# A change to a kernel

A Trainium2 kernel in Tile. Each change is traced through the code before it is run; then its result is given, and at the end why.

## The inputs

From the reference program:

~~~python
D_MODEL = 2048
BATCH = 1
SEQ = 256
DEPTH = 2
NSA_HEADS = 8
NSA_KV_HEADS = 2
NSA_HEAD_DIM = 64
NSA_GROUP = NSA_HEADS // NSA_KV_HEADS
NSA_WIDTH = NSA_HEADS * NSA_HEAD_DIM
NSA_KV_WIDTH = NSA_KV_HEADS * NSA_HEAD_DIM
CMP_LEN = 32
CMP_STRIDE = 16
CMP_HIDDEN = 256
SLC_BLOCK = 64
SLC_TOPK = 16
WINDOW = 512
Q_BLOCK = 128
ROPE_THETA = 500000.0
ROPE_DIMS = NSA_HEAD_DIM // 4
S5_WIDTH = 512
S5_GROUP_CH = 16
S5_GROUPS = S5_WIDTH // S5_GROUP_CH
S5_STATE = 64
GDN_HEADS = 8
GDN_HEAD_DIM = 128
GDN_WIDTH = GDN_HEADS * GDN_HEAD_DIM
GDN_CONV = 4
GDN_CHUNK = 64
MIX_WIDTH = NSA_WIDTH + S5_WIDTH + GDN_WIDTH
D_FF = 5504
FFN_CONV = 3
EPS = 1e-6
NEG_BIG = -1e30
IN_SPLITS = (NSA_WIDTH,) + (NSA_KV_WIDTH,) * 6 + (3 * NSA_HEADS, S5_WIDTH, 3 * GDN_WIDTH, GDN_WIDTH, GDN_HEADS, GDN_HEADS)
IN_COLS = sum(IN_SPLITS)
kernel_name = 'hymba_nsa_s5_gdn_convffn'
~~~

The reference program's inputs, by name, type and shape:

~~~text
x: float32 [1, 256, 2048]
attn_norm: float32 [2, 2048]
w_in: float32 [2, 2048, 5928]
nsa_q_norm: float32 [2, 64]
nsa_kc_norm: float32 [2, 64]
nsa_ks_norm: float32 [2, 64]
nsa_kw_norm: float32 [2, 64]
cmp_pe: float32 [2, 32, 64]
cmp_k_w1: float32 [2, 32, 64, 256]
cmp_k_w2: float32 [2, 256, 64]
cmp_v_w1: float32 [2, 32, 64, 256]
cmp_v_w2: float32 [2, 256, 64]
nsa_out_norm: float32 [2, 512]
s5_lam_re: float32 [2, 32, 64]
s5_lam_im: float32 [2, 32, 64]
s5_log_dt: float32 [2, 32]
s5_b_re: float32 [2, 32, 64, 16]
s5_b_im: float32 [2, 32, 64, 16]
s5_c_re: float32 [2, 32, 16, 64]
s5_c_im: float32 [2, 32, 16, 64]
s5_d: float32 [2, 512]
s5_w_glu: float32 [2, 512, 512]
s5_out_norm: float32 [2, 512]
gdn_conv: float32 [2, 4, 3072]
gdn_a_log: float32 [2, 8]
gdn_dt_bias: float32 [2, 8]
gdn_norm: float32 [2, 128]
w_out: float32 [2, 2048, 2048]
ffn_norm: float32 [2, 2048]
ffn_w_in: float32 [2, 2048, 11008]
ffn_conv: float32 [2, 3, 11008]
ffn_conv_b: float32 [2, 11008]
ffn_w_out: float32 [2, 5504, 2048]
~~~

## The kernel

This version passes the check below. Parts that the changes do not touch are left out, as marked.

~~~python
import numpy as np
import concourse.bass as bass
import concourse.tile as tile
from concourse import mybir
F32 = mybir.dt.float32
F32R = mybir.dt.float32r
BF16 = mybir.dt.bfloat16
AF = mybir.ActivationFunctionType
OP = mybir.AluOpType
AX = mybir.AxisListType
PSUM = bass.MemoryType.PSUM
DEPTH = 2
D = 2048
T = 256
KT = D // 128
FF = 5504
NF = FF // 128
EPS = 1e-6
# ... lines 19 to 24 left out
BASE = 16
LEVELS = (32, 64, 128)
C_Q, C_KC, C_VC, C_KS, C_VS, C_KW, C_VW = 0, 512, 640, 768, 896, 1024, 1152
C_NG, C_U, C_QKV, C_Z, C_A, C_B = 1280, 1304, 1816, 4888, 5912, 5920
def _cut(kts, n):
# ... lines 30 to 32 left out
    out, at = [], 0
    for i in range(m):
        w = q + (i < r)
        out.append(kts[at:at + w])
        at += w
    return out
def _gemm_parts(kts):
    return _cut(kts, 8)
def _weights():
# ... lines 42 to 62 stand in the diff
                u.append((("wo", o, c, i), len(p) * 128))
    for hf, fs in enumerate(HALVES):
        for f in fs:
            for s in "gu":
                for i, p in enumerate(_gemm_parts(range(KT))):
                    u.append((("f" + s, f, i), len(p) * 128))
        for c in range(16):
            for i, p in enumerate(_gemm_parts(fs)):
                u.append((("fo", hf, c, i), len(p) * 128))
    off, at = {}, 0
    for k, n in u:
        off[k] = (at, n)
        at += 128 * n
    return off, at
def _pack_weights(inp, l, off, total):
    out = np.empty(total, np.float32)
    def put(key, a):
        o, n = off[key]
        out[o:o + 128 * n].reshape(128, n)[...] = a.reshape(128, n)
    w = inp["w_in"][l].reshape(KT, 128, -1).transpose(1, 0, 2)
    xs = np.r_[C_VS:C_VS + 128, C_VW:C_VW + 128, C_NG:C_NG + 24, C_A:C_A + 8, C_B:C_B + 8]
    for i, (a, b) in enumerate(XS_KT):
        put(("xs", i), w[:, a:b, xs])
    heads = np.arange(64)
    def cols(key, idx, src, kts):
        for i, p in enumerate(_gemm_parts(kts)):
            put(key + (i,), src[:, p[0]:p[-1] + 1, idx])
    r = np.arange(128)
    for nm, c in (("kc", C_KC), ("vc", C_VC), ("ks", C_KS), ("kw", C_KW)):
# ... lines 92 to 111 left out
    for o, ks in enumerate(OUT_KT):
# ... lines 113 to 123 left out
def _place(items):
    off, at = {}, 0
# ... lines 126 to 209 left out
def _s5_mats(inp, l):
    out = np.zeros((4, 2, 64, 16, 2, 16), np.float32)
    for i, nm in enumerate(("b_re", "b_im", "c_re", "c_im")):
# ... lines 213 to 218 left out
class _K:
# ... lines 220 to 230 left out
    def tap(self, name, src):
        if name in self.taps:
# ... lines 233 to 245 stand in the diff
        nc.vector.tensor_scalar(t, ps[:, 0:2], scale, eps, OP.mult, OP.add)
        r = self.small([2], "ts_r")
# ... lines 248 to 254 stand in the diff
    def split_to(self, hi, lo, src):
        self.nc.scalar.activation(out=hi, in_=src, func=AF.Copy)
        self.nc.vector.tensor_tensor(lo, src, hi.bitcast(F32), OP.subtract)
    def load(self, key):
        o, n = self.woff[key]
        w = self.ap[f"w{self.l}"]
        raw = self.wp.tile([128, 1024], F32, name="raw", tag="raw", bufs=3)
        self.nc.sync.dma_start(raw[:, :n], bass.AP(tensor=w.tensor, offset=o, ap=[[n, 128], [1, n]]))
        return raw, n
    def weight(self, key):
        raw, n = self.load(key)
        hi = self.wp.tile([128, 1024], F32R, name="whi", tag="whi")
        lo = self.wp.tile([128, 1024], F32R, name="wlo", tag="wlo")
        self.split_to(hi[:, :n], lo[:, :n], raw[:, :n])
        return hi, lo
    def product(self, key, kts, xh, xl):
        ps = self.psg.tile([128, 512], F32, name="gps", tag="g")[:, 0:256]
        parts = _gemm_parts(kts)
        n, i = len(list(kts)), 0
        for j, part in enumerate(parts):
            hi, lo = self.weight(key + (j,))
            for m, k in enumerate(part):
                h, o = hi[:, 128 * m:128 * m + 128], lo[:, 128 * m:128 * m + 128]
                self.mm(ps, h, xh[k], start=(i == 0), stop=False)
                self.mm(ps, h, xl[k], start=False, stop=False)
# ... lines 280 to 288 stand in the diff
                for t in range(2):
                    s = slice(128 * t, 128 * t + 128)
# ... lines 291 to 296 stand in the diff
        xh, xl = [], []
        for k in range(KT):
            h = self.xp.tile([128, T], F32R, name="xh", tag="xh")
            o = self.xp.tile([128, T], F32R, name="xl", tag="xl")
            nc.scalar.activation(out=h, in_=self.x[k], func=AF.Identity, scale=self.p(gain, k))
            nc.vector.scalar_tensor_tensor(o, self.x[k], self.p(gain, k), h.bitcast(F32), OP.mult, OP.subtract)
            xh.append(h)
            xl.append(o)
        return xh, xl
    def squares(self):
        return self.xp.tile([128, T], F32, name="acc", tag="acc", bufs=1)
    def add_square(self, acc, k):
        nc = self.nc
        if k == 0:
            nc.gpsimd.tensor_tensor(acc, self.x[0], self.x[0], OP.mult)
            return
# ... lines 313 to 318 stand in the diff
        R = self.xp.tile([128, T], F32, name="R", tag="R", bufs=1)
        self.nc.scalar.activation(out=R, in_=ps[:, 0:256], func=AF.Copy)
        return t, r, R
    def conv(self, ps, R, tap, n, bias, pool, name):
# ... lines 323 to 326 left out
        if bias is None:
            nc.scalar.activation(out=a, in_=p, func=AF.Identity, scale=tap(n - 1))
        else:
            nc.scalar.activation(out=a, in_=p, func=AF.Identity, scale=tap(n - 1), bias=bias)
# ... lines 331 to 333 left out
    def ffn(self, last):
        nc, tc = self.nc, self.tc
        xh, xl = self.xparts("fn")
        _, _, R = self.norm(self.acc)
        with tc.tile_pool(name="ffn", bufs=2, reuse_waits="tile") as fp, \
                tc.tile_pool(name="ffg", bufs=23, reuse_waits="tile") as gp:
            for hf, fs in enumerate(HALVES):
                gh, gl = {}, {}
                for f in fs:
                    out = []
                    for s, j in (("g", f), ("u", NF + f)):
                        ps = self.product(("f" + s, f), range(KT), xh, xl)
# ... lines 346 to 361 left out
    def out_proj(self, o, xh, xl):
        nc = self.nc
        if o:
            self.acc = self.squares()
        for c in range(16):
            ps = self.product(("wo", o, c), OUT_KT[o], xh, xl)
            nc.vector.tensor_tensor(self.x[c], ps, self.x[c], OP.add)
            if o:
                self.add_square(self.acc, c)
    def later(self, *fs):
        self.queue.extend(fs)
    def step(self, n=1):
        for _ in range(min(n, len(self.queue))):
            self.queue.pop(0)()
    def pool(self, name, bufs, side="left", **k):
        p = self.tc.tile_pool(name=name, bufs=bufs, side=side, reuse_waits="tile", **k)
# ... lines 378 to 380 left out
    def mixers(self, xh, xl, kept):
        nc, tc = self.nc, self.tc
        mx = self.mx
        self.queue = []
        self.er, self.r, self.R = self.norm(self.acc)
        self.og = mx.tile([128, 2, 1024], F32, name="og")
# ... lines 387 to 391 left out
        self.zr = mx.tile([128, 2], F32, name="zr")
# ... lines 393 to 409 stand in the diff
                self.step(per)
# ... lines 411 to 416 stand in the diff
        raw = {}
        for nm in ("kc", "vc", "ks", "kw"):
            ps = self.product((nm,), range(KT), xh, xl)
            raw[nm] = self.ns.tile([128, T], F32, name="nraw", tag="nraw", bufs=3)
# ... lines 421 to 439 stand in the diff
        for k in OUT_KT[0]:
            mh[k], ml[k] = part("xh"), part("xl")
# ... lines 442 to 448 stand in the diff
                                        self.og[:, a, 128 * (h + e):128 * (h + e) + 128], self.c("ident"))
            for e in range(2):
                self.split_to(mh[8 + h + e], ml[8 + h + e], pt[:, 256 * e:256 * e + 256])
        self.out_proj(0, mh, ml)
        for g in OUT_KT[1]:
            mh[g], ml[g] = part("xh"), part("xl")
# ... lines 455 to 459 left out
        self.tap("og", self.og)
        self.close(nsa)
    def small_columns(self, ps):
        nc = self.nc
        lg = self.small([2, 40], "lg")
        for a in range(2):
            r = self.r[:, a:a + 1]
            nc.scalar.activation(out=self.vns[:, a, :], in_=ps[a][:, 0:256], func=AF.Identity, scale=r)
            nc.vector.tensor_scalar(lg[:, a, :], ps[a][:, 256:296], r, None, OP.mult)
        th = self.small([2, 24], "th")
        nc.scalar.activation(out=th, in_=lg[:, :, 0:24], func=AF.Tanh, scale=0.5)
        nc.vector.tensor_scalar(self.gates, th, 0.5, 0.5, OP.mult, OP.add)
        tb = self.small([2, 8], "tb")
        nc.scalar.activation(out=tb, in_=lg[:, :, 32:40], func=AF.Tanh, scale=0.5)
# ... lines 474 to 498 left out
    def windows(self, nm, raw):
        nc = self.nc
        t2 = self.ns.tile([128, 2, T], F32, name="t2" + nm)
        for kv in range(2):
            src = raw[64 * kv:64 * kv + 64, :]
            nc.gpsimd.dma_start(t2[0:64, kv, 0:240], src[:, 0:240])
            nc.gpsimd.dma_start(t2[64:128, kv, 0:240], src[:, 16:256])
            nc.vector.tensor_copy(t2[:, kv, 240:256], self.p("pe"))
# ... lines 507 to 513 stand in the diff
                w, _ = self.load(("w1" + s, q))
                for i in range(4):
                    ii = 4 * q + i
                    self.mm(hp[0:32, 256 * j:256 * j + 256], t2[:, :, ii], w[:, 256 * i:256 * i + 256],
                            start=(ii == 0), stop=(ii == 15))
# ... lines 519 to 535 stand in the diff
                            start=(f == 0), stop=(f == 1))
            self.vcm = self.ns.tile([128, 128], F32, name="vcm")
            nc.vector.tensor_scalar(self.vcm[0:15, :], vp[0:15, 0:128], 0.5, None, OP.mult)
            kc = self.ns.tile([128, 16], F32, name="kcm")
# ... lines 540 to 557 stand in the diff
            nc.vector.tensor_tensor(self.kcm[:, 0:15], kc[:, 0:15], sq[:, 0:15], OP.add)
    def gelu2(self, out, src, pool, name, shape):
# ... lines 560 to 563 left out
        nc.scalar.activation(out=a, in_=src, func=AF.Square)
        nc.vector.tensor_scalar(a, a, 0.044715, 1.0, OP.mult, OP.add)
        nc.vector.tensor_tensor(a, a, x, OP.mult)
        nc.scalar.activation(out=a, in_=a, func=AF.Tanh, scale=float(np.sqrt(2.0 / np.pi)))
        flat = out if len(out.shape) == 2 else out.rearrange("p a b -> p (a b)")
        nc.vector.scalar_tensor_tensor(flat, a, 1.0, x, OP.add, OP.mult)
# ... lines 570 to 576 stand in the diff
            nc.vector.tensor_tensor(t, rp.rearrange("p (a t) -> p a t", a=2), bc(self.c("rs")), OP.mult)
            nc.gpsimd.tensor_tensor(x[:, j:j + 2, :], x[:, j:j + 2, :], bc(self.c("rc")), OP.mult)
            nc.vector.tensor_tensor(x[:, j:j + 2, :], x[:, j:j + 2, :], t, OP.add)
# ... lines 580 to 586 stand in the diff
            for a in range(2):
                self.mm(st[:, 4 * j + 2 * a:4 * j + 2 * a + 2], sq[:, 128 * a:128 * a + 128], self.c("blk2"))
        f = self.ns.tile([128, 2, 2, 2], F32, name="kf")
# ... lines 590 to 596 stand in the diff
                for kv in range(2):
                    self.mm(fp[64 * kv:64 * kv + 64, o:o + 128], f[:, j, a, kv:kv + 1].to_broadcast([128, 64]),
                            self.c("ident"))
        for j, (k, g) in enumerate(((ks, "gks"), (kw, "gkw"))):
            nc.vector.scalar_tensor_tensor(kk[:, j, :], k, self.p(g), fp[:, 256 * j:256 * j + 256], OP.mult, OP.mult)
        self.rope(kk, 2, self.ns)
# ... lines 603 to 606 left out
    def nsa_query(self, g, ps):
        nc = self.nc
# ... lines 609 to 615 stand in the diff
    def nsa_attend(self):
# ... lines 617 to 622 left out
        for a in range(2):
            v = lambda t: t[:, a].rearrange("p g k -> p (g k)")
# ... lines 625 to 631 stand in the diff
                for g in range(4):
                    self.mm(cs[kv][:, a, g, 0:15], self.qr[r, g, 128 * a:128 * a + 128], self.kcm[r, 0:15])
        pc = ns.tile([128, 2, 8, 15], F32, name="pc")
        for a in range(2):
# ... lines 636 to 639 left out
            for kv in range(2):
                nc.vector.tensor_tensor(w[:, 4 * kv:4 * kv + 4], cs[kv][:, a, :, 0:15],
                                        sc[:, a, :, kv:kv + 1].to_broadcast([128, 4, 15]), OP.mult)
            nc.vector.tensor_tensor(w, w, msk("cadd"), OP.add)
            m = self.small([8], "cm")
            nc.vector.tensor_reduce(m, w, AX.X, OP.max)
# ... lines 646 to 648 left out
            nc.vector.tensor_reduce(m, w, AX.X, OP.add)
# ... lines 650 to 656 left out
        for a in range(2):
            nk = 128 * (a + 1)
# ... lines 659 to 665 stand in the diff
                nc.scalar.activation(out=t[0:15, :], in_=ct[0:15, :], func=AF.Copy)
                cts.append(t)
            for r, t in zip(halves, cts):
                self.mm(O[r, :], self.vcm[0:15, r], t[0:15, :], start=True, stop=False)
# ... lines 670 to 676 stand in the diff
                            self.mnegb.rearrange("p (o k) -> p o k", o=1).to_broadcast([128, 2, 128]),
# ... lines 678 to 680 left out
                    nc.vector.tensor_reduce(mx, s, AX.X, OP.max)
                    nc.vector.tensor_scalar(mx, mx, scal, -1.0, OP.mult, OP.mult)
                    p = ns.tile([128, 2, T], F32, name="pp", tag="pp", bufs=8)
                    ls = self.small([2], "ls")
                    for b in range(2):
                        nc.scalar.activation(out=p[:, b, 0:nk], in_=s[:, b, :], func=AF.Exp, scale=scal,
# ... lines 687 to 693 left out
            for b in range(2):
# ... lines 695 to 701 stand in the diff
                        t = ns.tile([128, 512], F32, name="pt", tag="pt", bufs=3)
                        if kv:
                            nc.vector.tensor_copy(t, tp)
                        else:
                            nc.scalar.activation(out=t, in_=tp, func=AF.Copy)
                        pts.append(t)
                    for kv, r in enumerate(halves):
                        self.mm(O[r, :], self.vns[:, kt, 128 * b + 64 * kv:128 * b + 64 * kv + 64], pts[kv],
                                start=False, stop=(b == 1 and kt == a))
            sq = ns.tile([128, 512], F32, name="osq", tag="rt", bufs=2)
# ... lines 712 to 723 stand in the diff
            for g in range(4):
# ... lines 725 to 731 stand in the diff
        b_re, b_im = self.s5t(), self.s5t()
        self.cm = s5.tile([128, 2, 16, 32], F32, name="cm")
        nc.scalar.dma_start(b_re, src[:, 0])
        nc.scalar.dma_start(b_im, src[:, 1])
        nc.scalar.dma_start(self.cm, src[:, 2:4])
        c_im = self.cm[:, 1]
        b_re, b_im = [t.rearrange("p (q h) -> p q h", q=16) for t in (b_re, b_im)]
        st = lambda n: self.sm.tile([128, 16], F32, name="s5" + n, tag="s5" + n, bufs=1)
        tt, ts, stt = nc.vector.tensor_tensor, nc.vector.tensor_scalar, nc.vector.scalar_tensor_tensor
        lre, lim = self.p("lre"), self.p("lim")
        dt, mag, th = st("dt"), st("mag"), st("th")
# ... lines 743 to 746 left out
        k = st("k")
# ... lines 748 to 753 left out
        sn, cs, t = st("sn"), st("cs"), st("t")
        nc.scalar.activation(out=sn, in_=th, func=AF.Sin)
        nc.scalar.activation(out=t, in_=th, func=AF.Sin, scale=0.5)
        tt(t, t, t, OP.mult)
        ts(cs, t, -2.0, 1.0, OP.mult, OP.add)
        br, bi, den, nr, cr, ci = st("br"), st("bi"), st("den"), st("nr"), st("cr"), st("ci")
# ... lines 760 to 786 left out
        for j in range(2):
            pt = self.mps()
# ... lines 789 to 794 left out
        pw = [(st("pc0"), st("ps0")), (st("pc1"), st("ps1"))]
        nc.vector.memset(tb[:, 0, :, 0:1], 1.0)
        nc.vector.memset(tb[:, 1, :, 0:1], 0.0)
        pc, pq = cs, sn
        n = 1
        t2 = st("t2")
        while n < SCAN:
# ... lines 802 to 821 left out
            pc, pq = nc_, ns_
# ... lines 823 to 843 stand in the diff
        pr = 4 * ct + q
        r = slice(32 * q, 32 * q + 32)
        bu = self.mps()
        for j in range(2):
            self.mm(bu[:, 256 * j:256 * j + 256], self.bt[r, j, ct, :], self.uT[r, ct, :])
# ... lines 849 to 856 left out
        W = s5.tile([128, 512], F32, name="tW", tag="tW", bufs=1)
        mg = self.mag[:, pr:pr + 1].to_broadcast([128, SCAN])
        ini = [0.0, 0.0]
        for c in range(NS):
# ... lines 861 to 863 left out
            if c < NS - 1:
# ... lines 865 to 869 left out
                nc.vector.scalar_tensor_tensor(e[:, 1:2], wr, pc, e[:, 0:1], OP.mult, OP.subtract)
# ... lines 871 to 886 stand in the diff
        nc.scalar.activation(out=a, in_=y, func=AF.Square)
        nc.vector.tensor_scalar(a, a, 0.044715, 1.0, OP.mult, OP.add)
        nc.vector.tensor_tensor(a, a, y, OP.mult)
        nc.scalar.activation(out=a, in_=a, func=AF.Tanh, scale=float(np.sqrt(2.0 / np.pi)))
        nc.vector.scalar_tensor_tensor(self.so[:, ct, :], a, 1.0, y, OP.add, OP.mult)
    def s5_finish(self):
        nc, s5 = self.nc, self.s5
        gh, gl, w = [], [], []
# ... lines 895 to 901 stand in the diff
                gl.append(o)
        def gate(ct):
            if ct == 0:
                w.extend(self.weight(("glu", i)) for i in range(2))
                st["acc"] = s5.tile([128, T], F32, name="s5acc")
            acc = st["acc"]
            ps = self.mps()[:, 0:256]
            for k in range(4):
                o = 512 * (k % 2) + 128 * ct
                hi, lo = w[k // 2][0][:, o:o + 128], w[k // 2][1][:, o:o + 128]
                self.mm(ps, hi, gh[k], start=(k == 0), stop=False)
                self.mm(ps, hi, gl[k], start=False, stop=False)
                self.mm(ps, lo, gh[k], start=False, stop=(k == 3))
            t = s5.tile([128, T], F32, name="s5t", tag="s5y")
            nc.scalar.activation(out=t, in_=ps, func=AF.Tanh, scale=0.25)
            y = self.so[:, ct, :]
            nc.vector.scalar_tensor_tensor(y, t, 1.0, y, OP.add, OP.mult)
            if ct == 0:
                nc.scalar.activation(out=acc, in_=y, func=AF.Square)
            else:
                q = s5.tile([128, T], F32, name="s5q", tag="s5a")
                nc.scalar.activation(out=q, in_=y, func=AF.Square)
                nc.gpsimd.tensor_tensor(acc, acc, q, OP.add)
        def norm():
            _, r = self.tokstat(st["acc"], 1.0 / 512, 16 * EPS)
            fp = self.spread(r)
            for ct in range(4):
                y = self.so[:, ct, :]
                nc.vector.scalar_tensor_tensor(y, y, self.p("gso", ct), fp[:, 0:256], OP.mult, OP.mult)
        self.later(parts, lambda: [gate(ct) for ct in range(4)], norm)
    def gdn_conv(self, h, j, ps):
# ... lines 933 to 935 left out
        nc.scalar.activation(out=t, in_=a, func=AF.Tanh, scale=0.5)
# ... lines 937 to 944 left out
    def gdn_head(self, h):
# ... lines 946 to 952 left out
        G = gd.tile([128, 384], F32, name="G", tag="G", bufs=1)
        mle, ones = self.c("mle"), self.c("ones")
# ... lines 955 to 961 stand in the diff
        E = gd.tile([128, 384], F32, name="E", tag="E", bufs=1)
        nc.scalar.activation(out=E, in_=df[:, 0:384], func=AF.Exp)
# ... lines 964 to 970 stand in the diff
        for a, p_ in enumerate((pa, pb)):
            j = gd.tile([128, 128], F32, name="junk", tag="junk", bufs=1)
# ... lines 973 to 982 left out
        nc.vector.scalar_tensor_tensor(nq[:, 0:512].rearrange("p (a i) -> p a i", a=2),
                                       pa.rearrange("p (a i) -> p a i", a=2), c[:, 0:1], eb(0, 256), OP.mult, OP.mult)
# ... lines 985 to 991 stand in the diff
            nc.scalar.activation(out=self.vb[:, e, a, :], in_=vp[:, 128 * a:128 * a + 128], func=AF.Identity,
# ... lines 993 to 999 stand in the diff
    def gdn_solve(self, h0):
# ... lines 1001 to 1003 left out
        diag = bass.AP(tensor=nq.tensor, offset=nq.offset, ap=[nq.ap[0], [768, 2], [512, 2], [1, 128]])
        v3 = lambda t: t.rearrange("p (e a i) -> p e a i", e=2, a=2)
        mk = lambda n: self.c(f"lv{n}").rearrange("p (a b i) -> p a b i", a=1, b=1).to_broadcast([128, 2, 2, 128])
        tl = lambda n: gd.tile([128, 512], F32, name=n, tag=n)
# ... lines 1008 to 1021 stand in the diff
            t = gd.tile([4 * nb, BASE, BASE], F32, name="bt", tag="bt", bufs=1)
# ... lines 1023 to 1068 stand in the diff
            self.mm(at(op, 2 * e + 1), nq[:, e, 640:768], w[:, e, 1, :], start=False, stop=True)
        f = self.small([4], "gf")
        for j in range(4):
            jk = gd.tile([128, 128], F32, name="junk", tag="junk", bufs=1)
            nc.scalar.activation(out=jk, in_=at(op, j), func=AF.Square, accum_out=f[:, j:j + 1])
        nc.vector.scalar_tensor_tensor(f, f, 1.0 / 128, fe.rearrange("p e a -> p (e a)"), OP.mult, OP.add)
        nc.gpsimd.tensor_tensor(f, f, self.c("mhalf")[:, 0:4], OP.pow)
# ... lines 1076 to 1084 stand in the diff
            zr = self.zr[:, a:a + 1]
# ... lines 1086 to 1095 stand in the diff
        with pool("const", 1) as cp, pool("par", 1) as self.pp, pool("w", 3) as self.wp, \
                pool("xp", 16) as xp, pool("xq", 2) as xq, pool("sm", 2) as self.sm, pool("mix", 1) as self.mx, \
# ... lines 1098 to 1104 stand in the diff
                if l == 0:
                    res, rp = self.pool("res", 1)
                    self.parm = self.params("parm")
                    self.residual(rp, kept)
                    self.cst = cp.tile([128, self.ap["cst"].shape[1]], F32, name="cst")
                    nc.scalar.dma_start(self.cst, self.ap["cst"])
                    self.identb = cp.tile([128, 128], BF16, name="identb")
# ... lines 1112 to 1126 stand in the diff
                if l == self.depth - 1:
                    for i in range(4):
                        nc.sync.dma_start(self.ap["y"][:, 4 * i:4 * i + 4, :], self.xt[:, 4 * i:4 * i + 4, :])
                else:
                    kept = dr.tile([128, KT, T], F32, name=f"kept{l}")
                    for i in range(4):
                        nc.scalar.dma_start(kept[:, 4 * i:4 * i + 4, :], self.xt[:, 4 * i:4 * i + 4, :])
# ... lines 1134 to 1137 left out
    def residual(self, pool, src):
        xt = pool.tile([128, KT, T], F32, name="xt")
# ... lines 1140 to 1146 stand in the diff
        self.nc.scalar.dma_start(t, a)
        return t
class _Two:
    def __init__(self, many, few):
        self.many, self.few = many, few
    def tile(self, shape, dt, name, tag, **k):
        return (self.many if tag in ("xh", "xl") else self.few).tile(shape, dt, name=name, tag=tag, **k)
def _arrays(inputs, depth=DEPTH):
# ... lines 1155 to 1157 left out
    arrays = {"x": np.ascontiguousarray(inp["x"][0].reshape(T, KT, 128).transpose(2, 1, 0)), "cst": cst}
# ... lines 1159 to 1165 left out
def kernel(**inputs):
# ... lines 1167 to 1171 left out
    ap["y"] = nc.dram_tensor("y", (128, KT, T), F32, kind="ExternalOutput").ap()
# ... lines 1173 to 1177 left out
~~~

## The check

Each version is built for the chip and then run in the instruction-level simulator with its race detector on. The run must end, and the outputs must be finite and agree with the reference within bounds. A version can fail by a data race, a semaphore race, a deadlock, NaN or inf, wrong values, a read of memory that it has not written, or a refusal by the build. The simulator fills memory that was never written with NaN and refuses most reads of bytes that still belong to an earlier tile. Tile gives a tile its slot at its first write; tiles of one tag take their slots in the order in which the code first writes them, while other ready work may be reordered; a deadlock over slots is found when the kernel is built.

## Change 1, to the kernel above

~~~diff
--- before.py
+++ after.py
@@ -42,21 +42,29 @@
     u = []
     for i, (a, b) in enumerate(XS_KT):
         u.append((("xs", i), (b - a) * 296))
-    cols = [("u", i) for i in range(4)]
-    for h in range(8):
-        cols += [("gq", h), ("gk", h), ("gv", h)]
-    cols += [("kc",), ("vc",), ("ks",), ("kw",)] + [("q", g) for g in range(4)]
-    for c in cols:
-        for i, p in enumerate(_gemm_parts(range(KT))):
-            u.append((c + (i,), len(p) * 128))
+    def cols(*keys):
+        for c in keys:
+            for i, p in enumerate(_gemm_parts(range(KT))):
+                u.append((c + (i,), len(p) * 128))
+    def head(h):
+        cols(("gq", h), ("gk", h), ("gv", h))
+    cols(*[("u", i) for i in range(4)])
+    for c in range(2):
+        head(2 * c)
+        head(2 * c + 1)
+        for i in range(8):
+            u.append((("z", c, i), 2 * 512))
+    head(4)
+    head(5)
+    for i in range(2):
+        u.append((("glu", i), 2 * 512))
+    cols(("kc",), ("vc",), ("ks",), ("kw",))
+    head(6)
     for s in "kv":
         for i in range(4):
             u.append((("w1" + s, i), 4 * 256))
-    for i in range(2):
-        u.append((("glu", i), 2 * 512))
-    for c in range(2):
-        for i in range(8):
-            u.append((("z", c, i), 2 * 512))
+    head(7)
+    cols(*[("q", g) for g in range(4)])
     for o, ks in enumerate(OUT_KT):
         for c in range(16):
             for i, p in enumerate(_gemm_parts(ks)):
@@ -233,13 +241,13 @@
             self.nc.sync.dma_start(self.taps[name], src)
     def mm(self, out, lhsT, rhs, start=True, stop=True):
         self.nc.tensor.matmul(out, lhsT, rhs, start=start, stop=stop)
-    def mps(self):
-        return self.psm.tile([128, 512], F32, name="mps", tag="m")
+    def mps(self, tag="m"):
+        return self.psm.tile([128, 512], F32, name="mps" + tag, tag=tag, bufs=1 if tag == "m" else 2)
     def small(self, shape, name):
         return self.sm.tile([128] + shape, F32, name=name, tag=name)
     def tokstat(self, acc, scale, eps):
         nc = self.nc
-        ps = self.mps()
+        ps = self.mps("h")
         for a in range(2):
             self.mm(ps[:, a:a + 1], acc[:, 128 * a:128 * a + 128], self.c("ones")[:, 0:1])
         t = self.small([2], "ts_t")
@@ -248,7 +256,7 @@
         nc.gpsimd.tensor_tensor(r, t, self.c("mhalf")[:, 0:2], OP.pow)
         return t, r
     def spread(self, r):
-        ps = self.mps()
+        ps = self.mps("h")
         for a in range(2):
             self.mm(ps[:, 128 * a:128 * a + 128], r[:, a:a + 1].to_broadcast([128, 128]), self.c("ident"))
         return ps
@@ -280,9 +288,9 @@
                 self.mm(ps, o, xh[k], start=False, stop=(i == n - 1))
                 i += 1
         return ps
-    def product_tok(self, units, xh, xl, n):
+    def product_tok(self, units, xh, xl, n, after=lambda i: None):
         ps = [self.psg.tile([128, 512], F32, name="gps", tag="g")[:, 0:n] for _ in range(2)]
-        for key, a, b in units:
+        for i, (key, a, b) in enumerate(units):
             hi, lo = self.weight(key)
             for k in range(a, b):
                 h, o = hi[:, (k - a) * n:(k - a + 1) * n], lo[:, (k - a) * n:(k - a + 1) * n]
@@ -291,6 +299,7 @@
                     self.mm(ps[t], xh[k][:, s], h, start=(k == 0), stop=False)
                     self.mm(ps[t], xh[k][:, s], o, start=False, stop=False)
                     self.mm(ps[t], xl[k][:, s], h, start=False, stop=(k == KT - 1))
+            after(i)
         return ps
     def xparts(self, gain):
         nc = self.nc
@@ -313,6 +322,20 @@
         s = self.xp.tile([128, T], F32, name="sq", tag="sq", bufs=1)
         nc.gpsimd.tensor_tensor(s, self.x[k], self.x[k], OP.mult)
         nc.gpsimd.tensor_tensor(acc, acc, s, OP.add)
+    def first_squares(self, pool):
+        nc = self.nc
+        q = pool.tile([128, KT // 4, 4 * T], F32, name="q4")
+        for i in range(4):
+            nc.scalar.activation(out=q[:, i], in_=self.xt[:, 4 * i:4 * i + 4, :].rearrange("p k t -> p (k t)"),
+                                 func=AF.Square)
+        add = lambda o, a, b: nc.vector.tensor_tensor(o, a, b, OP.add)
+        add(q[:, 0], q[:, 0], q[:, 1])
+        add(q[:, 2], q[:, 2], q[:, 3])
+        add(q[:, 0], q[:, 0], q[:, 2])
+        add(q[:, 0, 0:512], q[:, 0, 0:512], q[:, 0, 512:1024])
+        acc = self.squares()
+        add(acc, q[:, 0, 0:256], q[:, 0, 256:512])
+        return acc
     def norm(self, acc):
         t, r = self.tokstat(acc, 1.0 / D, EPS)
         ps = self.spread(r)
@@ -393,17 +416,18 @@
         gdn, self.gd = self.pool("gdn", 2)
         s5, self.s5 = self.pool("s5", 1, "right")
         nc.vector.tensor_scalar(self.zr, self.r, 0.5, None, OP.mult)
-        self.s5_tables()
         ps = self.product_tok([(("xs", i), a, b) for i, (a, b) in enumerate(XS_KT)], xh, xl, 296)
         self.small_columns(ps)
+        self.uT = self.s5.tile([128, 4, T], F32, name="uT")
         for i in range(4):
             ps = self.product(("u", i), range(KT), xh, xl)
             nc.vector.tensor_tensor(self.uT[:, i, :], ps, self.R, OP.mult)
+        self.s5_tables()
         for i in range(4):
             self.s5_tile(i)
         self.s5_finish()
-        per = -(-len(self.queue) // 22)
-        for h in range(8):
+        per = -(-len(self.queue) // 24)
+        def head(h):
             for j, nm in enumerate(("gq", "gk", "gv")):
                 ps = self.product((nm, h), range(KT), xh, xl)
                 self.gdn_conv(h, j, ps)
@@ -411,6 +435,18 @@
             self.gdn_head(h)
             if h % 2:
                 self.gdn_solve(h - 1)
+        def gate(c):
+            ps = self.product_tok([(("z", c, i), 2 * i, 2 * i + 2) for i in range(8)], xh, xl, 512,
+                                  lambda i: self.step(per if i % 2 else 0))
+            self.gdn_gate(c, ps)
+        head(0)
+        gate(0)
+        head(1)
+        head(2)
+        head(3)
+        gate(1)
+        head(4)
+        head(5)
         self.step(len(self.queue))
         self.close(s5)
         nsa, self.ns = self.pool("nsa", 1, "right")
@@ -421,19 +457,18 @@
             nc.vector.tensor_tensor(raw[nm], ps, self.R, OP.mult)
             if nm in ("kc", "vc"):
                 self.windows(nm, raw[nm])
+        self.nsa_keys(raw["ks"], raw["kw"])
+        head(6)
         self.compress()
-        self.nsa_keys(raw["ks"], raw["kw"])
+        head(7)
         self.nsa_queries_begin()
         for g in range(4):
             ps = self.product(("q", g), range(KT), xh, xl)
             self.nsa_query(g, ps)
         self.nsa_attend()
-        for c in range(2):
-            ps = self.product_tok([(("z", c, i), 2 * i, 2 * i + 2) for i in range(8)], xh, xl, 512)
-            self.gdn_out(c, ps)
         self.close(gdn)
         self.res, rp = self.pool("res", 1)
-        self.xt = self.residual(rp, kept)
+        self.residual(rp, kept)
         self.parf = self.params("parf")
         part = lambda t: self.xp.tile([128, T], F32R, name=t, tag=t)
         mh, ml = {}, {}
@@ -442,7 +477,7 @@
         for k in range(4):
             self.split_to(mh[4 + k], ml[4 + k], self.so[:, k, :])
         for h in range(0, 8, 2):
-            pt = self.mps()
+            pt = self.mps("h")
             for e in range(2):
                 for a in range(2):
                     nc.tensor.transpose(pt[:, 256 * e + 128 * a:256 * e + 128 * a + 128],
@@ -507,7 +542,7 @@
         setattr(self, "t2" + nm, t2)
     def compress(self):
         nc, tc = self.nc, self.tc
-        hp = self.mps()
+        hp = self.mps("h")
         for j, s in enumerate("kv"):
             t2 = getattr(self, "t2" + s + "c").rearrange("p k (n i) -> p (k n) i", i=16)
             for q in range(4):
@@ -519,17 +554,17 @@
         if True:
             hs = self.ns.tile([128, 512], F32, name="hs", tag="rt", bufs=2)[0:32]
             nc.scalar.activation(out=hs, in_=hp[0:32, :], func=AF.Copy)
-            ht = self.mps()
+            ht = self.mps("h")
             for j in range(4):
                 self.mm(ht[:, 32 * j:32 * j + 32], hs[:, 128 * j:128 * j + 128], self.c("sel")[0:32, :])
             g = self.ns.tile([128, 4, 32], F32, name="cg")
             self.gelu2(g, ht[:, 0:128], self.ns, "cg", [128, 128])
-            kp = self.mps()
+            kp = self.mps("h")
             for kv in range(2):
                 for f in range(2):
                     self.mm(kp[64 * kv:64 * kv + 64, 0:15], self.p("w2k", 64 * f, 64), g[:, f, 16 * kv:16 * kv + 15],
                             start=(f == 0), stop=(f == 1))
-            vp = self.mps()
+            vp = self.mps("h")
             for kv in range(2):
                 for f in range(2):
                     self.mm(vp[0:15, 64 * kv:64 * kv + 64], g[:, 2 + f, 16 * kv:16 * kv + 15], self.p("w2v", 64 * f, 64),
@@ -540,18 +575,18 @@
             sq = self.ns.tile([128, 16], F32, name="kcsq")
             nc.scalar.activation(out=kc[:, 0:15], in_=kp[:, 0:15], func=AF.Copy, scale=0.5)
             nc.scalar.activation(out=sq[:, 0:15], in_=kp[:, 0:15], func=AF.Square, scale=0.5)
-            sp = self.mps()
+            sp = self.mps("h")
             self.mm(sp[0:15, 0:2], sq[:, 0:15], self.c("blk2"))
             f = self.ns.tile([128, 2], F32, name="kcf")
             nc.vector.tensor_scalar(f[0:15], sp[0:15, 0:2], EPS, None, OP.add)
             nc.gpsimd.tensor_tensor(f[0:15], f[0:15], self.c("mhalf")[0:15, 0:2], OP.pow)
-            fp = self.mps()
+            fp = self.mps("h")
             for kv in range(2):
                 self.mm(fp[64 * kv:64 * kv + 64, 0:15], f[0:15, kv:kv + 1].to_broadcast([15, 64]),
                         self.c("ident")[0:15, 0:15])
             nc.vector.scalar_tensor_tensor(kc[:, 0:15], kc[:, 0:15], self.p("gkc"), fp[:, 0:15], OP.mult, OP.mult)
             self.kcm = self.ns.tile([128, 16], F32, name="kcr")
-            rp = self.mps()
+            rp = self.mps("h")
             self.mm(rp[:, 0:15], self.c("perm"), kc[:, 0:15])
             nc.vector.tensor_tensor(sq[:, 0:15], rp[:, 0:15], self.c("kcs")[:, 0:15], OP.mult)
             nc.vector.tensor_tensor(kc[:, 0:15], kc[:, 0:15], self.c("kcc")[:, 0:15], OP.mult)
@@ -570,7 +605,7 @@
     def rope(self, x, n, pool):
         nc = self.nc
         for j in range(0, n, 2):
-            rp = self.mps()
+            rp = self.mps("h")
             self.mm(rp, self.c("perm"), x[:, j:j + 2, :].rearrange("p a t -> p (a t)"))
             t = pool.tile([128, 2, T], F32, name="rt", tag="rt", bufs=2)
             bc = lambda a: a.rearrange("p (o t) -> p o t", o=1).to_broadcast([128, 2, T])
@@ -580,7 +615,7 @@
     def nsa_keys(self, ks, kw):
         nc = self.nc
         self.kk = kk = self.ns.tile([128, 2, T], F32, name="kk")
-        st = self.mps()
+        st = self.mps("h")
         for j, k in enumerate((ks, kw)):
             sq = self.ns.tile([128, T], F32, name="ksq", tag="qsq", bufs=2)
             nc.scalar.activation(out=sq, in_=k, func=AF.Square)
@@ -590,7 +625,7 @@
         ff = f.rearrange("p j a k -> p (j a k)")
         nc.vector.tensor_scalar(ff, st[:, 0:8], EPS, None, OP.add)
         nc.gpsimd.tensor_tensor(ff, ff, self.c("mhalf")[:, 0:8], OP.pow)
-        fp = self.mps()
+        fp = self.mps("h")
         for j in range(2):
             for a in range(2):
                 o = 256 * j + 128 * a
@@ -609,7 +644,7 @@
         sq = self.ns.tile([128, T], F32, name="qsq", tag="qsq", bufs=2)
         nc.scalar.activation(out=sq, in_=ps, func=AF.Square)
         nc.scalar.activation(out=self.qg[:, g, :], in_=ps, func=AF.Identity, scale=self.p("gq"))
-        st = self.mps()
+        st = self.mps("h")
         for a in range(2):
             self.mm(st[:, 2 * a:2 * a + 2], sq[:, 128 * a:128 * a + 128], self.c("blk2"))
         nc.vector.tensor_copy(self.qst[:, :, g, :], st[:, 0:4].rearrange("p (a k) -> p a k", a=2))
@@ -625,7 +660,7 @@
             nc.vector.tensor_scalar(v(sc), v(self.qst), eq[:, a:a + 1], None, OP.add)
         nc.gpsimd.tensor_tensor(q16(sc), q16(sc), self.c("mhalf"), OP.pow)
         nc.vector.tensor_scalar(q16(sc), q16(sc), 0.125, None, OP.mult)
-        cs = [self.mps()[:, 0:128].rearrange("p (a g n) -> p a g n", a=2, g=4) for _ in range(2)]
+        cs = [self.mps("h")[:, 0:128].rearrange("p (a g n) -> p a g n", a=2, g=4) for _ in range(2)]
         for kv in range(2):
             r = slice(64 * kv, 64 * kv + 64)
             for a in range(2):
@@ -659,7 +694,7 @@
             O = self.mps()
             cts = []
             for kv in range(2):
-                ct = self.mps()
+                ct = self.mps("s")
                 for g in range(4):
                     nc.tensor.transpose(ct[0:15, 128 * g:128 * g + 128], pc[:, a, 4 * kv + g, :], self.c("ident"))
                 t = ns.tile([128, 512], F32, name="pt", tag="pt", bufs=3)
@@ -670,7 +705,7 @@
             P = []
             for kv, r in enumerate(halves):
                 for g in range(4):
-                    sp = self.mps()
+                    sp = self.mps("h")
                     s = sp[:, 0:2 * nk].rearrange("p (b k) -> p b k", b=2)
                     self.mm(s, self.qr[r, g, 128 * a:128 * a + 128], self.kk[r, :, 0:nk], start=True, stop=False)
                     self.mm(s[:, :, 128 * a:128 * a + 128], self.identb,
@@ -695,7 +730,7 @@
                 for kt in range(a + 1):
                     pts = []
                     for kv in range(2):
-                        tp = self.mps()
+                        tp = self.mps("s")
                         for g in range(4):
                             nc.tensor.transpose(tp[:, 128 * g:128 * g + 128],
                                                 P[4 * kv + g][:, b, 128 * kt:128 * kt + 128], self.c("ident"))
@@ -712,12 +747,12 @@
             nc.scalar.activation(out=sq, in_=O, func=AF.Square)
             nc.vector.tensor_tensor(sq[:, 0:256], sq[:, 0:256], sq[:, 256:512], OP.add)
             nc.vector.tensor_tensor(sq[:, 0:128], sq[:, 0:128], sq[:, 128:256], OP.add)
-            st = self.mps()
+            st = self.mps("s")
             self.mm(st[:, 0:1], sq[:, 0:128], self.c("ones")[:, 0:1])
             f = self.small([1], "of")
             nc.vector.tensor_scalar(f, st[:, 0:1], 1.0 / 512, EPS, OP.mult, OP.add)
             nc.gpsimd.tensor_tensor(f, f, self.c("mhalf")[:, 0:1], OP.pow)
-            fp = self.mps()
+            fp = self.mps("s")
             self.mm(fp[:, 0:128], f.to_broadcast([128, 128]), self.c("ident"))
             fs = ns.tile([128, 128], F32, name="ofs", tag="ofs", bufs=2)
             nc.scalar.activation(out=fs, in_=fp[:, 0:128], func=AF.Copy)
@@ -725,7 +760,7 @@
                 nc.vector.scalar_tensor_tensor(self.no[:, g, 128 * a:128 * a + 128], O[:, 128 * g:128 * g + 128],
                                                self.p("gno", g), fs, OP.mult, OP.mult)
     def s5t(self, dt=F32):
-        return self.s5.tile([128, 512], dt, name="s5tmp", tag="s5tmp", bufs=5)
+        return self.s5.tile([128, 512], dt, name="s5tmp", tag="s5tmp", bufs=4)
     def s5_tables(self):
         nc, s5 = self.nc, self.s5
         src = self.ap[f"s5m{self.l}"].rearrange("p m (q h) -> p m q h", q=16)
@@ -823,21 +858,11 @@
             pw.reverse()
             n *= 2
         self.tb, self.pend = tb, (pc, pq)
-        self.uT = s5.tile([128, 4, T], F32, name="uT")
     def s5_tile(self, ct):
-        xs, yp = {}, {}
+        xs = {}
         for q in range(4):
             self.later(lambda q=q: xs.__setitem__(q, self.s5_pair(ct, q)))
-            if q % 2:
-                self.later(lambda q=q: self.s5_sum(ct, q - 1, xs, yp))
-        self.later(lambda: self.s5_out(ct, yp))
-    def s5_sum(self, ct, q0, xs, ys):
-        yp = ys.setdefault(0, None) or self.mps()
-        ys[0] = yp
-        for j in range(2):
-            for q in (q0, q0 + 1):
-                self.mm(yp[32 * q:32 * q + 32, 0:256], self.cm[:, j, 4 * ct + q, :], xs[q][:, 256 * j:256 * j + 256],
-                        start=(j == 0), stop=(j == 1))
+        self.later(lambda: self.s5_out(ct, xs))
     def s5_pair(self, ct, q):
         nc, s5 = self.nc, self.s5
         sh = [128, 2, NS, SCAN]
@@ -871,16 +896,20 @@
                 nc.vector.tensor_tensor(e[:, 2:3], wi, pc, OP.mult)
                 nc.vector.scalar_tensor_tensor(e[:, 3:4], wr, pq, e[:, 2:3], OP.mult, OP.add)
                 ini = [e[:, 1:2], e[:, 3:4]]
-        X = s5.tile([128, 512], F32, name="tX", tag="tX", bufs=4)
+        X = s5.tile([128, 512], F32, name="tX", tag="tX", bufs=5)
         B = self.s5t()
         nc.gpsimd.tensor_tensor(v(X), v(W), cb, OP.mult)
         nc.gpsimd.tensor_tensor(v(B), v(W), sb, OP.mult)
         nc.gpsimd.tensor_tensor(X[:, 0:256], X[:, 0:256], B[:, 256:512], OP.subtract)
         nc.gpsimd.tensor_tensor(X[:, 256:512], X[:, 256:512], B[:, 0:256], OP.add)
         return X
-    def s5_out(self, ct, ys):
+    def s5_out(self, ct, xs):
         nc, s5 = self.nc, self.s5
-        yp = ys[0]
+        yp = self.mps()
+        for j in range(2):
+            for q in range(4):
+                self.mm(yp[32 * q:32 * q + 32, 0:256], self.cm[:, j, 4 * ct + q, :], xs[q][:, 256 * j:256 * j + 256],
+                        start=(j == 0), stop=(j == 1))
         y = s5.tile([128, T], F32, name="s5y", tag="s5y")
         nc.vector.scalar_tensor_tensor(y, self.uT[:, ct, :], self.p("sd", ct), yp[:, 0:256], OP.mult, OP.add)
         a = s5.tile([128, T], F32, name="s5a", tag="s5a")
@@ -895,7 +924,7 @@
         st = {}
         def parts():
             for ct in range(4):
-                ho = s5.tile([128, 512], F32R, name="tX", tag="tX", bufs=4)
+                ho = s5.tile([128, 512], F32R, name="tX", tag="tX", bufs=5)
                 h, o = ho[:, 0:256], ho[:, 256:512]
                 self.split_to(h, o, self.so[:, ct, :])
                 gh.append(h)
@@ -955,7 +984,7 @@
         nc.vector.tensor_scalar(G[:, 0:128], mle, g1, None, OP.mult)
         nc.vector.tensor_scalar(G[:, 128:256], ones, g1, None, OP.mult)
         nc.vector.tensor_scalar(G[:, 256:384], mle, g2, None, OP.mult)
-        df = self.mps()
+        df = self.mps("h")
         self.mm(df[:, 0:256], self.c("mgt"), G[:, 0:256], start=True, stop=False)
         self.mm(df[:, 128:256], ones, G[:, 256:384], start=False, stop=True)
         self.mm(df[:, 256:384], self.c("mgt"), G[:, 256:384])
@@ -964,7 +993,7 @@
         Ev = bass.AP(tensor=E.tensor, offset=E.offset, ap=[E.ap[0], [256, 2], [1, 128]])
         nc.gpsimd.tensor_tensor(Ev, Ev, mle.rearrange("p (o i) -> p o i", o=1).to_broadcast([128, 2, 128]), OP.mult)
         kq = self.kq
-        pa, pb = self.mps(), self.mps()
+        pa, pb = self.mps("h"), self.mps("h")
         self.mm(pa, kq[:, 0, 0:128], kq.rearrange("p a t -> p (a t)"))
         self.mm(pb[:, 0:256].rearrange("p (a i) -> p a i", a=2), kq[:, 0, 128:256], kq[:, :, 128:256])
         S = self.small([2], "gS")
@@ -985,7 +1014,7 @@
         nc.vector.scalar_tensor_tensor(nq[:, 512:768].rearrange("p (a i) -> p a i", a=2),
                                        pb[:, 0:256].rearrange("p (a i) -> p a i", a=2), c[:, 1:2], eb(256, 384),
                                        OP.mult, OP.mult)
-        vp = self.mps()
+        vp = self.mps("h")
         for a in range(2):
             nc.tensor.transpose(vp[:, 128 * a:128 * a + 128], self.vt[:, 128 * a:128 * a + 128], self.c("ident"))
         for a in range(2):
@@ -993,7 +1022,7 @@
                                  scale=sk[:, a:a + 1])
         qs = gd.tile([128, T], F32, name="qs", tag="cvt")
         nc.scalar.activation(out=qs, in_=kq[:, 1, :], func=AF.Square)
-        sp = self.mps()
+        sp = self.mps("h")
         for a in range(2):
             self.mm(sp[:, a:a + 1], qs[:, 128 * a:128 * a + 128], ones[:, 0:1])
         nc.vector.tensor_scalar(self.fe[:, e, :], sp[:, 0:2], 512 * EPS, 4 * 512 * EPS * EPS, OP.mult, OP.add)
@@ -1008,14 +1037,15 @@
         at = lambda t, j: t[:, 128 * j:128 * j + 128]
         nb = 128 // BASE
         scr = self.scr[(h0 // 2) % 2]
+        pitch = 129 * 128
+        blocks = lambda d: bass.AP(tensor=d.tensor, offset=d.offset, ap=[[129 * BASE, 4 * nb], [128, BASE], [1, BASE]])
+        whole = lambda d, t, n: bass.AP(tensor=d.tensor, offset=d.offset + pitch * t,
+                                        ap=[[128, 128], [pitch, n], [1, 128]])
         for e in range(2):
-            nc.sync.dma_start(scr[0][2 * e:2 * e + 2].rearrange("a p i -> p a i"), diag[:, e])
-        blocks = lambda d, j: bass.AP(tensor=d.tensor, offset=d.offset + 128 * 128 * j,
-                                      ap=[[129 * BASE, nb], [128, BASE], [1, BASE]])
+            nc.sync.dma_start(whole(scr[0], 2 * e, 2), diag[:, e])
         bk = gd.tile([4 * nb, BASE, BASE], F32, name="bk", tag="bk")
         ub = gd.tile([4 * nb, BASE, BASE], F32, name="ub", tag="ub")
-        for j in range(4):
-            nc.sync.dma_start(bk[nb * j:nb * j + nb], blocks(scr[0], j))
+        nc.sync.dma_start(bk, blocks(scr[0]))
         nc.gpsimd.tensor_copy(ub, self.c("eyeb")[0:4 * nb].rearrange("p (r c) -> p r c", r=BASE))
         for j in range(BASE - 1):
             n, m = j + 1, BASE - 1 - j
@@ -1023,46 +1053,45 @@
             nc.gpsimd.tensor_tensor(t[:, 0:n, 0:m], ub[:, 0:n, j:j + 1].to_broadcast([4 * nb, n, m]),
                                     bk[:, j:j + 1, n:].to_broadcast([4 * nb, n, m]), OP.mult)
             nc.gpsimd.tensor_tensor(ub[:, 0:n, n:], ub[:, 0:n, n:], t[:, 0:n, 0:m], OP.subtract)
-        for j in range(4):
-            nc.sync.dma_start(blocks(scr[1], j), ub[nb * j:nb * j + nb])
+        nc.sync.dma_start(blocks(scr[1]), ub)
         U, Tm = tl("gU"), tl("gT")
-        nc.sync.dma_start(U.rearrange("p (t i) -> p t i", t=4), scr[1].rearrange("t p i -> p t i"))
-        tp = self.mps()
+        nc.sync.dma_start(U.rearrange("p (t i) -> p t i", t=4), whole(scr[1], 0, 4))
+        tp = self.mps("s")
         for j in range(4):
             nc.tensor.transpose(at(tp, j), at(U, j), ident)
         nc.scalar.activation(out=Tm, in_=tp, func=AF.Copy)
         for n in LEVELS:
             N = tl("gN")
             nc.gpsimd.tensor_tensor(v3(N), diag, mk(n), OP.mult)
-            pp = self.mps()
+            pp = self.mps("s")
             for j in range(4):
                 self.mm(at(pp, j), at(N, j), at(Tm, j))
             P = tl("gP")
             nc.scalar.activation(out=P, in_=pp, func=AF.Copy)
-            du = self.mps()
+            du = self.mps("s")
             for j in range(4):
                 self.mm(at(du, j), at(P, j), at(U, j))
             if n < 128:
-                dt = self.mps()
+                dt = self.mps("s")
                 for j in range(4):
                     self.mm(at(dt, j), at(U, j), at(P, j))
             nc.vector.tensor_tensor(U, U, du, OP.subtract)
             if n < 128:
                 nc.vector.tensor_tensor(Tm, Tm, dt, OP.subtract)
         w = gd.tile([128, 2, 2, 128], F32, name="gw", tag="gw", bufs=1)
-        wp = self.mps()
+        wp = self.mps("s")
         for e in range(2):
             self.mm(at(wp, e), at(U, 2 * e), vb[:, e, 0, :])
         nc.scalar.activation(out=w[:, :, 0, :], in_=wp[:, 0:256].rearrange("p (e d) -> p e d", e=2), func=AF.Copy)
-        xp = self.mps()
+        xp = self.mps("s")
         for e in range(2):
             self.mm(at(xp, e), nq[:, e, 128:256], w[:, e, 0, :])
         nc.vector.tensor_tensor(vb[:, :, 1, :], vb[:, :, 1, :], xp[:, 0:256].rearrange("p (e d) -> p e d", e=2), OP.subtract)
-        wp = self.mps()
+        wp = self.mps("s")
         for e in range(2):
             self.mm(at(wp, e), at(U, 2 * e + 1), vb[:, e, 1, :])
         nc.scalar.activation(out=w[:, :, 1, :], in_=wp[:, 0:256].rearrange("p (e d) -> p e d", e=2), func=AF.Copy)
-        op = self.mps()
+        op = self.mps("s")
         for e in range(2):
             self.mm(at(op, 2 * e), nq[:, e, 256:384], w[:, e, 0, :])
             self.mm(at(op, 2 * e + 1), nq[:, e, 384:512], w[:, e, 0, :], start=True, stop=False)
@@ -1076,9 +1105,9 @@
         for e in range(2):
             for a in range(2):
                 j = 2 * e + a
-                nc.scalar.activation(out=self.og[:, a, 128 * (h0 + e):128 * (h0 + e) + 128], in_=at(op, j),
-                                     func=AF.Identity, scale=f[:, j:j + 1])
-    def gdn_out(self, c, ps):
+                o = self.og[:, a, 128 * (h0 + e):128 * (h0 + e) + 128]
+                nc.vector.scalar_tensor_tensor(o, at(op, j), f[:, j:j + 1], o, OP.mult, OP.mult)
+    def gdn_gate(self, c, ps):
         nc, gd = self.nc, self.gd
         gn = self.p("gdnn").rearrange("p (o d) -> p o d", o=1).to_broadcast([128, 4, 128])
         for a in range(2):
@@ -1086,10 +1115,8 @@
             t = gd.tile([128, 512], F32, name="zt", tag="gw", bufs=1)
             nc.scalar.activation(out=t, in_=ps[a], func=AF.Tanh, scale=zr)
             nc.vector.scalar_tensor_tensor(t, t, 1.0, ps[a], OP.add, OP.mult)
-            v = t.rearrange("p (h d) -> p h d", h=4)
-            nc.vector.scalar_tensor_tensor(v, v, zr, gn, OP.mult, OP.mult)
-            o = self.og[:, a, 512 * c:512 * c + 512]
-            nc.vector.tensor_tensor(o, o, t, OP.mult)
+            nc.vector.scalar_tensor_tensor(self.og[:, a, 512 * c:512 * c + 512].rearrange("p (h d) -> p h d", h=4),
+                                           t.rearrange("p (h d) -> p h d", h=4), zr, gn, OP.mult, OP.mult)
     def run(self):
         nc, tc = self.nc, self.tc
         pool = lambda name, bufs, **k: tc.tile_pool(name=name, bufs=bufs, **k)
@@ -1098,7 +1125,7 @@
                 pool("dr", 1, space=bass.MemoryType.DRAM) as dr, \
                 pool("psg", 3, space=PSUM) as self.psg, pool("psm", 5, space=PSUM) as self.psm:
             self.xp = _Two(xp, xq)
-            self.scr = [[dr.tile([4, 128, 128], F32, name=f"scr{i}{j}") for j in range(2)] for i in range(2)]
+            self.scr = [[dr.tile([4, 129 * 128], F32, name=f"scr{i}{j}") for j in range(2)] for i in range(2)]
             kept = self.ap["x"]
             for l in range(self.depth):
                 self.l = l
@@ -1112,15 +1139,12 @@
                     self.mnegb = cp.tile([128, 128], BF16, name="mnegb")
                     nc.vector.tensor_copy(self.identb, self.c("ident"))
                     nc.vector.tensor_copy(self.mnegb, self.c("mneg"))
-                    self.acc = self.squares()
-                    for k in range(KT):
-                        self.add_square(self.acc, k)
+                    self.acc = self.first_squares(rp)
                     parts = self.xparts("an")
-                    zero = rp.tile([128, 512], F32, name="zero")
+                    zero = rp.tile([128, 516], F32, name="zero")
                     nc.gpsimd.memset(zero, 0.0)
                     for i in range(2):
-                        nc.scalar.dma_start(self.scr[i][1].rearrange("t p i -> p t i"),
-                                            zero.rearrange("p (t i) -> p t i", t=4))
+                        nc.scalar.dma_start(self.scr[i][1].rearrange("t (p i) -> (t p) i", i=516), zero)
                     self.close(res)
                 self.mixers(*parts, kept)
                 self.ffn(l == self.depth - 1)
@@ -1140,7 +1164,7 @@
         for i in range(4):
             self.nc.scalar.dma_start(xt[:, 4 * i:4 * i + 4, :], src[:, 4 * i:4 * i + 4, :])
         self.x = [xt[:, k, :] for k in range(KT)]
-        return xt
+        self.xt = xt
     def params(self, name):
         a = self.ap[f"{name}{self.l}"]
         t = self.pp.tile([128, a.shape[1]], F32, name=name, tag=name)
~~~

### Trace

1. The hunks in order.
 - `_weights`: the same key families, laid out in a new order.
 - `mps(tag)`: tag "m" gets 1 bank, "h" and "s" get 2 each. `tokstat`, `spread`, the GDN head, `compress`, `rope` and the keys move to "h"; `gdn_solve` and part of `nsa_attend` move to "s".
 - `product_tok`: an `after` callback per unit.
 - `first_squares`: new, tile `q4` of 16 KiB per partition.
 - `mixers`: `uT` and its products come before `s5_tables`; the z gate runs between heads; heads 6 and 7 run inside NSA; `nsa_keys` precedes `compress`.
 - S5: `s5tmp` 5 to 4, `tX` 4 to 5, `s5_sum` folded into `s5_out`.
 - `gdn_solve`: DRAM scratch pitched at 129*128, with merged DMAs; the final scaling multiplies into `og`.
 - `gdn_gate` writes `og`; `zero` becomes [128, 516]; `residual` sets `self.xt`.

2. Weight keys. Is a key lost? Heads: 0 to 3 in the `c` loop, then 4, 5, 6, 7. `z` has c 0..1 with 8 units each, `glu` 2, `w1k` and `w1v` 4 each, then `kc`, `vc`, `ks`, `kw`, four `u` and four `q`. Every old key is there once with its old size, and `load` looks offsets up by key.

3. PSUM total. `psg` has 3 banks and `psm` now has 1+2+2 = 5, so 8 of 8 banks.

4. Tag "m", one bank. Printed users: `pt` in `s5_tables`, `bu`, `yp`, the gate `ps`, and `O`. The old `s5_sum` took `yp` at q=1 and kept it over the `bu` of q=2 and 3, which one bank would not survive. Now `yp = self.mps()` stands in `s5_out`, after all four pairs, and its printed reader is `nc.vector.scalar_tensor_tensor(y, ...)` in that function. Each gate `ps` is read by a Tanh before the next. `O` lives for one trip of `a`, and inside that trip all printed allocations are "s" or "h". The next `O` needs only the previous trip's `no` writes, which precede it.

5. Tag "h", two banks, in first-write order.
 - GDN head: `df`, `pa`, `pb`, `vp`, `sp`. `pb` needs `df` free, and `E` has read it. `vp` needs `pa`, whose last printed use is the `nq[:, 0:512]` write before it. `sp` needs `pb`, read by the `nq[:, 512:768]` write.
 - `compress`: hp, ht, kp, vp, sp, fp, rp. `kp` needs `hp`, copied to `hs`; `vp` needs `ht`, read in `gelu2`; `sp` needs `kp`, read by `kc` and `sq`; `fp` needs `vp`, read by `vcm`; `rp` needs `sp`, read by `f`.
 - `nsa_attend`: `cs` holds both banks; the `sp` tiles come after the `w` products that read `cs`.
 No reader stands behind an allocation that needs its bank.

6. Tag "s". In `gdn_solve`: tp, pp, du, dt per level. Level 32: `pp` takes the second bank and is copied to `P`; `du` needs `tp`, copied to `Tm`; `dt` needs `pp`, already copied. At level 64 `pp` needs `du`, read by the subtract into `U`. At 128 there is no `dt`; then wp, xp, wp, op each need the one two back, whose reader precedes. In `nsa_attend`, `ct`, `tp`, `st`, `fp` are each read before the second next.

7. `yp` accumulation. Four groups are now open at once in one bank: j outer, q inner, outputs at partitions 32q. Does a later `start` clear an earlier group? The Trainium skill's page on PSUM says that what a first matmul clears is the bank times the quadrants it writes, so q=1 leaves q=0's bits alone. Each j=1 matmul then adds onto its own quadrant.

8. `tX` and `s5tmp`. Four X tiles live until `s5_out`; the fifth slot serves pair (1,0), and pair (1,1) reuses X0, freed by `s5_out(0)` earlier in the queue. `parts` takes four. `s5tmp` at 4: `b_re`, `b_im` and `B` are printed, but the other `s5t()` calls, in the omitted stretches of `s5_tables` and `s5_pair`, are not. If the tables keep five alive, and no other ready work can be reordered to free one of them, four slots would deadlock. The deciding lines are left out, so this remains open. Space is neutral: 2 KiB down, 2 KiB up.

9. Queue. Per `ct` there are 4 pairs and 1 output, so 20, plus 3 is 23, and `per` = ceil(23/24) = 1. Heads 0 to 5 give 18 steps; each gate steps at i = 1, 3, 5, 7, giving 8. 26 covers 23, and `self.step(len(self.queue))` drains before `close(s5)`. `uT` is written before any queued reader is issued, and `s5_tables` precedes the first step. During a z product two "g" banks are held; the queued work uses "m" and "h" only. The glu weights take two of three `whi` slots after unit i's matmuls have been issued, and one queue item uses them up.

10. `og` order. `gate(0)` fills columns 0:512 before `head(1)` solves heads 0 and 1; `gate(1)` fills 512:1024 after `head(3)` and before `head(5)` solves 4 and 5. So `o` is written before `stt(o, at(op, j), f, o)`. That instruction has one PSUM tensor input and one SBUF; the output equals `in1` exactly. `zt` shares tag "gw" with `w`, and the previous `w` is finished in its own solve. `zr` is computed at the start of `mixers`. The product is the old one, reordered.

11. DRAM scratch. Pitch 129*128 = 16512 = 8 * 129 * 16, so block 8j+b starts at 16512j + 2064b, which is row 16b, column 16b of matrix j. Block 7 ends at 14448 + 1920 + 15 = 16383, inside the written 16384; the pad is not read from `scr[0]`. `whole(scr[0], 2, 2)` covers matrices 2 and 3. Shapes agree: [128,2,128], [32,16,16], [128,4,128]. Zeroing: 128*516 = 66048 = 4*16512, and 16512/516 = 32, so (t p) is 128 rows. All of `scr[1]` is zero before the blocks land. Ordering over these hand-built patterns comes from Tile's access tracking, on the same DRAM tile.

12. `first_squares`. `self.xt` is set by `residual` first. Four ScalarE squares fill `q4`; the sums over i, then 1024 to 512 to 256, add all 16 k tiles into `acc`, which lives in `xp`, so closing `res` is harmless. `res` grows by 16 KiB plus 32 bytes while `gdn`, `s5` and `nsa` are closed; the total cannot be formed.

13. NSA order. `nsa_keys` needs `ks` and `kw` only; `kw` reuses `kc`'s `nraw` slot, consumed by `windows`. `compress` reads the `t2` tiles, which have their own names. `gdn` stays open until after `nsa_attend`, as heads 6 and 7 need.

14. Weighing. The riskiest new access is the pitched scratch, closed by 8*16*129 = 16512. The riskiest resource is the single "m" bank, closed by `yp` moving into `s5_out`. One open point is `s5tmp` at 4, where a failure would be a slot deadlock at build; no printed line shows it. The forecast is that the version passes.

Verdict before the run: it passes the check (chance of passing: 79 in 100).

### Result

The version passed the check.

## Why change 1 passed

A near version read memory that it had not written, or went out of bounds:

~~~text
RuntimeError: Attempt to read data for sbuf tensor og_196 (id: 49) accessed memory that's uninitialized
~~~

From that version to this one:

~~~diff
--- before.py
+++ after.py
@@ -441,6 +441,6 @@
             self.gdn_gate(c, ps)
         head(0)
+        gate(0)
         head(1)
-        gate(0)
         head(2)
         head(3)
~~~

The place that could most easily have broken is the new multiply in `gdn_solve`. The removed code wrote `og` with `nc.scalar.activation(out=self.og[...], in_=at(op, j), ...)`, and `gdn_out` multiplied by the gate afterwards. Now `gdn_gate` writes `og`, and the solve reads it as an operand: `nc.vector.scalar_tensor_tensor(o, at(op, j), f[:, j:j + 1], o, OP.mult, OP.mult)`. So the gate columns must be written first.

`head` solves when `h % 2`, so `head(1)` touches columns 0:256 of `og`. `gate(0)` fills 0:512 and stands before `head(1)`, so every byte is written. `head(3)` uses 256:512, also filled. `gate(1)` fills 512:1024 before `head(5)` and `head(7)`.

The near version calls `gate(0)` after `head(1)`. The solve of heads 0 and 1 then reads `og` where nothing has written. The message names `og_196` as uninitialized, and these two calls are the only difference. Program order decides it: Tile orders accesses to the same bytes as the code issues them and cannot put a later write before an earlier read of them. The rule comes from the code and the message. On a chip (not run) the product would take whatever bytes lay there.

The trace in hindsight. Step 10 decided it: it put `gate(0)` before `head(1)` and `gate(1)` before `head(5)`, the order that the near version breaks. Step 14 named the scratch pitch and the "m" bank as riskiest and left this read out.

Step 9 has one false claim: "The glu weights take two of three `whi` slots after unit i's matmuls have been issued". With `per` = 1 the steps run 3, 4, 9, 4, 3, 3. Items 4 to 7 and 17 to 20 fall inside the z products; the glu item is the 22nd, so it runs in `head(4)`, not in `product_tok`.

Step 8 rested on left-out lines; the pass settles that four `s5tmp` slots suffice in the simulator's build. It also settles the space doubt of step 12. That step names the wrong pool for `acc`: `_Two` sends the tag "acc" to `few`, which is `xq` and not `xp`; `xq` outlives `res` too, so its conclusion holds.

To carry over. When an update turns a plain write into a read-modify-write of a tile, and the initial write moves to another routine, list each reader's columns in call order and check that the writer of those columns is called first.
